# A change to a kernel

A Trainium2 kernel in raw Bass. Each change is traced through the code before it is run; then its result is given, and at the end why.

## The inputs

From the reference program:

~~~python
D_MODEL = 2048
BATCH = 1
SEQ = 256
DEPTH = 1
N_META = 16
BLOCK = 128
PAD = BLOCK - N_META
EPS = 1e-6
NEG = -1e30
FOX_HEADS = 8
FOX_HEAD_DIM = D_MODEL // 16
FOX_WIDTH = FOX_HEADS * FOX_HEAD_DIM
CONV_CH = D_MODEL // 2
CONV_K = 3
GLA_HEADS = 4
GLA_DK = D_MODEL // 16
GLA_DV = D_MODEL // 8
GLA_RANK = 16
GLA_TAU = 16.0
D_FF = D_MODEL * 11 // 4
MLP_CONV_K = 3
SPLIT_SIZES = (FOX_WIDTH, FOX_WIDTH, FOX_WIDTH, FOX_HEADS,
               CONV_CH, CONV_CH, CONV_CH,
               GLA_HEADS * GLA_DK, GLA_HEADS * GLA_DK, GLA_HEADS * GLA_DV, GLA_HEADS * GLA_DV, GLA_RANK,
               D_MODEL, D_MODEL, D_MODEL)
N_IN = sum(SPLIT_SIZES)
SPLIT_POINTS = tuple(sum(SPLIT_SIZES[:i + 1]) for i in range(len(SPLIT_SIZES) - 1))
FOX_F_START = 3 * FOX_WIDTH
kernel_name = 'hybrid_fox_shortconv_gla_block'
_drawn_inputs = setup_inputs
def setup_inputs(seed: int = 0) -> dict:
    key = jax.random.key(seed)
    ks = jax.random.split(key, 20)
    def nrm(k, shape, scale):
        return jax.random.normal(k, shape, jnp.float32) * scale
    w_in = nrm(ks[3], (DEPTH, D_MODEL, N_IN), D_MODEL ** -0.5)
    w_in = w_in.at[:, :, FOX_F_START:FOX_F_START + FOX_HEADS].multiply(0.1)
    return {
        'x': nrm(ks[0], (BATCH, SEQ, D_MODEL), 1.0),
        'meta_tokens': nrm(ks[1], (N_META, D_MODEL), 1.0),
        'norm1_g': 1.0 + nrm(ks[2], (DEPTH, D_MODEL), 0.1),
        'w_in': w_in,
        'fox_b_f': 3.0 + nrm(ks[4], (DEPTH, FOX_HEADS), 0.1),
        'gate_b': nrm(ks[5], (DEPTH, 3 * D_MODEL), 0.01),
        'conv_w': nrm(ks[6], (DEPTH, CONV_K, CONV_CH), CONV_K ** -0.5),
        'gla_w_g2': nrm(ks[7], (DEPTH, GLA_RANK, GLA_HEADS * GLA_DK), GLA_RANK ** -0.5),
        'gla_b_g': nrm(ks[8], (DEPTH, GLA_HEADS * GLA_DK), 0.1),
        'gla_norm_g': 1.0 + nrm(ks[9], (DEPTH, GLA_HEADS * GLA_DV), 0.1),
        'w_a_o': nrm(ks[10], (DEPTH, FOX_WIDTH, D_MODEL), FOX_WIDTH ** -0.5),
        'w_b_o': nrm(ks[11], (DEPTH, CONV_CH, D_MODEL), CONV_CH ** -0.5),
        'w_c_o': nrm(ks[12], (DEPTH, GLA_HEADS * GLA_DV, D_MODEL), (GLA_HEADS * GLA_DV) ** -0.5),
        'w_o': nrm(ks[13], (DEPTH, D_MODEL, D_MODEL), D_MODEL ** -0.5),
        'norm2_g': 1.0 + nrm(ks[14], (DEPTH, D_MODEL), 0.1),
        'w_up': nrm(ks[15], (DEPTH, D_MODEL, 2 * D_FF), D_MODEL ** -0.5),
        'mlp_conv_w': nrm(ks[16], (DEPTH, MLP_CONV_K, 2 * D_FF), MLP_CONV_K ** -0.5),
        'w_down': nrm(ks[17], (DEPTH, D_FF, D_MODEL), D_FF ** -0.5),
        'final_norm_g': 1.0 + nrm(ks[18], (D_MODEL,), 0.1),
    }
def setup_inputs(seed=0):
    import zlib
    import numpy as np
    out = dict(_drawn_inputs(seed))
    spreads = {}
    factors = {'fox_b_f': 50.656, 'gate_b': 24.155, 'gla_b_g': 4.522}
    for name, (base, spread) in spreads.items():
        noise = np.random.default_rng([zlib.crc32(name.encode()), seed]).standard_normal(out[name].shape)
        drawn = base * np.exp(spread * noise) if base else spread * noise
        out[name] = __import__('jax').numpy.asarray(drawn.astype(out[name].dtype))
    for name, factor in factors.items():
        out[name] = (out[name] * factor).astype(out[name].dtype)
    return out
~~~

## The kernel

This version passes the check below. Parts that the changes do not touch are left out, as marked.

~~~python
from contextlib import ExitStack
import concourse.bass as bass
from concourse import mybir
ALU = mybir.AluOpType
ACT = mybir.ActivationFunctionType
F32 = mybir.dt.float32
F32R = mybir.dt.float32r
AX_X = mybir.AxisListType.X
P = 128
EPS = 1e-6
NEG = -1e30
SLOTS = 4
LOOK = 3
KJ = 4
COLS = 256
DCOLS = 512
class Phase:
    def __init__(self, prev, trips, segments, double=()):
# ... lines 19 to 22 left out
        last = min(segments[-1], prev.segments[-1]) if prev else SLOTS
# ... lines 24 to 40 left out
def hybrid_layer(nc, x, meta_tokens, norm1_g, w_in, fox_b_f, gate_b, conv_w, gla_w_g2, gla_b_g,
                 gla_norm_g, w_a_o, w_b_o, w_c_o, w_o, norm2_g, w_up, mlp_conv_w, w_down,
                 final_norm_g, out):
    _, SEQ, D = x.shape
    META = meta_tokens.shape[0]
    T = META + SEQ
    KT = D // P
    FH = fox_b_f.shape[1]
    CONV_K, CH = conv_w.shape[1:]
    FW = w_a_o.shape[1]
    RANK, GK = gla_w_g2.shape[1:]
    GH = GK // P
# ... lines 53 to 56 left out
    Q0 = META - (CONV_K - 1)
    NQ = T - Q0
    QM = META - Q0
    C0 = Q0 - (CONV_K - 1)
    NC = T - C0
# ... lines 62 to 81 left out
    NWC, XC = 32, 256
    BR = Phase(None, GH, [4] * 9, double=(3,))
# ... lines 84 to 86 left out
    DN = Phase(UP, D // DCOLS // 2, [4] * 11)
    DK = KJ * COLS // DCOLS
    DQ = FT // DK
    BR_SET, BR_PER = (0, 0), (4, 4)
    SCQ, MXQ = 12, 24
    FS = T // 2
    NCV = CONV_K * CH // P
    GT_SET = tuple(BR_SET[s] + BR.trips * BR_PER[s] for s in range(2))
# ... lines 95 to 97 left out
    with ExitStack() as ctx:
        def sem(name):
            return ctx.enter_context(nc.semaphore(name))
        keep = ExitStack()
        def sb(name, shape, dt=F32, scope=None):
# ... lines 103 to 108 stand in the diff
        hi = sb("hi", [P, SLOTS, KJ * COLS], F32R)
        lo = sb("lo", [P, SLOTS, KJ * COLS], F32R)
        hT = sb("hT", [P, KT, T])
        par = sb("par", [P, 2 * KT + 3 * KT + 8 + GH])
        cvw = sb("cvw", [P, CONV_K, CH // P])
        mcw = sb("mcw", [P, CONV_K, 2 * FT])
        N2, GB, GN, BG = KT, 2 * KT, 5 * KT, 5 * KT + 8
        NPAR = BG + GH
        ones_r = sb("ones_r", [32 + FH, P], F32R)
        ident = sb("ident", [P, P])
# ... lines 119 to 128 left out
        bf = sb("bf", [FH, 1])
# ... lines 130 to 132 left out
        pro = ExitStack()
        xa = sb("xa", [P, XC], F32, pro)
        xb = sb("xb", [P, 2, D], F32, pro)
        prow = sb("prow", [P, 5, P], F32, pro)
        nw = sb("nw", [P, KT, NWC], F32, pro)
        nws = sb("nws", [P, KT, NWC], F32, pro)
        wg2 = sb("wg2", [P, GK], F32, pro)
        fsel = sb("fsel", [P, FH], F32, pro)
        msel = sb("msel", [P, META], F32, pro)
        diag = sb("diag", [P, T], F32, pro)
        nrw = sb("nrw", [P, T], F32, pro)
        fmin = sb("fmin", [FH, T], F32, pro)
# ... lines 145 to 152 stand in the diff
        bo_h = sb("bo_h", [P, 3, BKT, NQ], F32R, br_out)
        bo_l = sb("bo_l", [P, 3, BKT, NQ], F32R, br_out)
        brt = ExitStack()
        ball = sb("ball", [P, GH, T], F32, brt)
        crow = sb("crow", [FH, T], F32, brt)
        ctok = sb("ctok", [P, 2, FH], F32, brt)
        ctok0 = sb("ctok0", [QM, FH], F32, brt)
# ... lines 160 to 188 left out
        cc, ch = fv[:, :, 0:NC], fk[:, :, 0:NC]
# ... lines 190 to 223 left out
        NG = D // DCOLS
# ... lines 225 to 233 left out
        set_free = [sem("set0_free"), sem("set1_free")]
        vec = sem("vec")
        x_in = [sem(f"x_in{c}") for c in range(4)]
        xa_in, xa_ps, xa_copied, wg2_in = sem("xa_in"), sem("xa_ps"), sem("xa_copied"), sem("wg2_in")
        g1_in, g1_ps, g1_ok = sem("g1_in"), sem("g1_ps"), sem("g1_ok")
# ... lines 239 to 244 left out
        par_t, par_ok = sem("par_t"), sem("par_ok")
        xt_ps, xt_copied, x_squared = sem("xt_ps"), sem("xt_copied"), sem("x_squared")
        msum_ps, stat_inv, stat_root, diag_ready, rs1_ps, rs1_ready = (
            sem(n) for n in ("msum_ps", "stat_inv", "stat_root", "diag_ready", "rs1_ps", "rs1_ready"))
        sel_ready = sem("sel_ready")
        xg_hi, xg_lo = sem("xg_hi"), sem("xg_lo")
        narrow_ps, nrw_ready, f_abs = sem("narrow_ps"), sem("nrw_ready"), sem("f_abs")
        z_ps, z_abs, z_min, z_exp, z_log, f_log = (sem(n) for n in ("z_ps", "z_abs", "z_min", "z_exp", "z_log", "f_log"))
# ... lines 253 to 286 left out
        def subs(row):
            return row.rearrange("p (i t) -> p i t", t=SB)
        def chunks(row):
            return row[:, META:T].rearrange("p (c t) -> p c t", c=2)
        wi = w_in[0]
# ... lines 292 to 302 stand in the diff
                    sp.sem_inc(sp_turn, 1)
                s = ph.slot(q)
                sp.dma_start(panel(raw, s), w[k0 * P:(k0 + KJ) * P, bass.ds(col, COLS)].rearrange("(j p) n -> p j n", p=P)
# ... lines 306 to 311 stand in the diff
                    branch_panels(i, p_, col)
                    if i + p_ == 0:
                        for at, src, rows in ((N2, norm2_g[0], KT),
                                              (GB, gate_b[0], 3 * KT), (GN, gla_norm_g[0], 8), (BG, gla_b_g[0], GH)):
                            sp.dma_start(prow[at:at + rows, 0, :], src.rearrange("(a b) -> a b", b=P)).then_inc(par_in, 16)
                        sp.dma_start(prow[0:CONV_K * CH // P, 1, :],
                                     conv_w[0].rearrange("k (a b) -> (k a) b", b=P)).then_inc(par_in, 16)
                        sp.dma_start(bf[:], fox_b_f[0].rearrange("(a b) -> a b", b=1)).then_inc(small_in, 16)
                        sp.wait_ge(g1_ps, 1)
                        for k in range(CONV_K):
                            sp.dma_start(prow[0:2 * FT, 2 + k, :], mlp_conv_w[0, k].rearrange("(a b) -> a b", b=P)).then_inc(par_in, 16)
                for q in range(4):
                    sp.wait_ge(lo_ready, BR.before(i, 12 + q))
# ... lines 325 to 344 left out
            for i in range(DN.trips):
                for q in range(DN.n):
                    sp.wait_ge(lo_ready, DN.before(i, q))
                    k0, g = (q % DQ) * DK, 2 * i + q // DQ
                    if q % DQ == 0:
                        sp.sem_inc(sp_turn, 1)
# ... lines 351 to 353 left out
                    if i == 0 and q == SLOTS:
                        sp.wait_ge(set_free[1], DN_SET[1])
                        sp.dma_start(gf[:].rearrange("p g n -> p (g n)"), final_norm_g.partition_broadcast(P)).then_inc(gf_in, 16)
            for n, (g, b) in enumerate(((0, 0), (1, 0), (NG - 1, 0), (0, 1), (NG - 1, 1))):
                sp.wait_ge(y_scaled, n + 1)
                store(sp, g, b)
            sp.wait_ge(y_out, 2 * NG * 16)
        @block.gpsimd
        def _(pool):
            nc.gpsimd.memset(ident[:], 0.0).then_inc(const_set, 1)
# ... lines 364 to 368 left out
            nc.gpsimd.memset(wg2[:], 0.0).then_inc(narrow_zero, 1)
# ... lines 370 to 397 left out
            nc.gpsimd.dma_start(nw[:, :, 0:FH], wi[:, FOX_F:FOX_F + FH].rearrange("(k p) n -> p k n", p=P)).then_inc(narrow_in, 16)
            nc.gpsimd.dma_start(nw[:, :, FH:FH + RANK],
                                wi[:, GLA_LR:GLA_LR + RANK].rearrange("(k p) n -> p k n", p=P)).then_inc(narrow_in, 16)
            for j in range(4):
                nc.gpsimd.dma_start(wg2[NWC * j + FH:NWC * j + FH + RANK, :], gla_w_g2[0]).then_inc(wg2_in, 16)
            pool.wait_ge(narrow_in, 32)
            pool.wait_ge(g1_ok, 1)
            nc.gpsimd.tensor_tensor(nws[:], nw[:], g1[:].unsqueeze(2).broadcast_to([P, KT, NWC]), ALU.mult).then_inc(narrow_ok, 1)
# ... lines 406 to 411 left out
        def _(act):
            def round_panel(ph, i, q):
                s = ph.slot(q)
                act.wait_ge(landed[s], ph.landed(i, q))
                act.wait_ge(panel_used, ph.before(i, q))
                nc.scalar.copy(hi[:, s, :], raw[:, s, :]).then_inc(hi_ready, 1)
            def pair_done(ph, i, q):
                act.wait_ge(panel_used, ph.panel(i, q) + 1)
            act.sem_inc(hi_ready, SLOTS)
            act.wait_ge(const_set, 3)
# ... lines 422 to 477 stand in the diff
            def mixers(i, q):
                if q == 0:
                    act.wait_ge(b_ready, i + 1)
                    nc.scalar.activation(bh[:], ball[:, bass.ds(i, 1), :].rearrange("p a t -> p (a t)"),
                                         ACT.Copy, scale=1.0 / 16).then_inc(bh_ready, 1)
# ... lines 483 to 487 left out
                if q == 4:
                    act.wait_ge(off_sub, i + 1)
                    nc.scalar.activation(ql[:, :, META:T], ql[:, :, META:T], ACT.Abs)
                    nc.scalar.activation(ql[:, LV - 1, 0:META], ql[:, LV - 1, 0:META], ACT.Abs).then_inc(off_abs, 1)
# ... lines 492 to 495 left out
                if q == 8:
                    act.wait_ge(kd_ps, i + 1)
                    nc.scalar.copy(kdtok0[:], AUX[0][0:META, 0:P])
                    nc.scalar.copy(kdtok[:], AUX[0][:, P:2 * P]).then_inc(kdtok_ready, 1)
                if q == 11:
                    act.wait_ge(gv_ps, i + 1)
                    nc.scalar.copy(gvt[:].rearrange("p c v -> p (c v)"), AUX[2][:, 0:2 * DV])
                    nc.scalar.copy(gvt0[:], AUX[3][0:META, 0:DV]).then_inc(gvt_ready, 1)
                if q == 13:
                    act.wait_ge(st0_ps, i + 1)
                    nc.scalar.copy(state[:, 0, :], AUX[3][:, 0:DV]).then_inc(st0_ready, 1)
# ... lines 507 to 513 left out
                if q == 17:
                    act.wait_ge(vt_ps, i + 1)
                    nc.scalar.copy(vtok[:].rearrange("p c h d -> p (c h d)"), AUX[2])
                    nc.scalar.copy(vtok0[:].rearrange("p h d -> p (h d)"), AUX[1][0:META, 0:2 * P]).then_inc(vtok_ready, 1)
# ... lines 518 to 520 left out
                if q == 21:
                    act.wait_ge(ctok_ps, i + 1)
                    nc.scalar.copy(ctok[:].rearrange("p b h -> p (b h)"), AUX[2][:, 0:2 * FH])
                    nc.scalar.copy(ctok0[:], AUX[2][0:QM, 2 * FH:3 * FH]).then_inc(ctok_copied, 1)
                if q in (22, 23):
                    h = q - 22
                    act.wait_ge(smax_ready, i * 2 + (h + 1))
                    for rows, a, b, t in ((P, 0, T, 0), (P, T, T + META + P, 1), (QM, T + META + P, 432, 2)):
                        ins = nc.scalar.activation(sc[0:rows, h, a:b], sc[0:rows, h, a:b], ACT.Exp,
                                                   bias=nmax[0:rows, h, t:t + 1], accum_out=psum_row[0:rows, h, t:t + 1])
# ... lines 531 to 534 left out
                if q in (26, 28):
# ... lines 536 to 539 left out
                    nc.scalar.copy(pt[:], AUX[0][:, 0:384])
                    nc.scalar.copy(pt0[:], AUX[2][0:META, 0:2 * P + QM]).then_inc(pt_copied, 1)
                if q == 27:
                    act.wait_ge(oc_full, i + 1)
                    nc.scalar.copy(bo_h[:, 2, bass.ds(i * 2, 2), :], sil[:]).then_inc(oc_hi, 1)
                if q == 30:
                    act.wait_ge(pv_ps, i * 2 + 2)
# ... lines 547 to 553 stand in the diff
                        mixers(i, q - SCQ)
                    elif i > 0:
                        mixers(i - 1, q + MXQ)
                    if q == SCQ - 1:
                        act.wait_ge(ob_full, i + 1)
                        nc.scalar.copy(bo_h[:, 1, bass.ds(i * 2, 2), :], cy).then_inc(ob_hi, 1)
            def gate_trip(i, first):
                for q in range(GT.n):
                    round_panel(GT, i, q + LOOK)
# ... lines 563 to 566 left out
                    if q in (3, 7, 11):
                        g = q // 4
                        act.wait_ge(set_free[g % 2], i * 3 + (GT_SET[g % 2] + (1 + g // 2)))
                        for n in range(2):
                            ins = nc.scalar.activation(gate[:, g, n, :], gate[:, g, n, :], ACT.Sigmoid,
                                                       bias=par[:, bass.ds(i * 2 + (GB + g * KT + n), 1)])
                        ins.then_inc(gate_ready, 1)
                    if q == GT.n - 1:
                        act.wait_ge(mix_full, i + 1)
                        nc.scalar.copy(mix_h[:, bass.ds(i * 2, 2), :], mixf[:]).then_inc(mix_hi, 1)
# ... lines 577 to 579 left out
            with act.Fori(0, WO.trips) as i:
                for q in range(WO.n):
                    round_panel(WO, i, q + LOOK)
                    if q % 4 == 3:
                        pair = q // 4
                        act.wait_ge(set_free[pair], i + (WO_SET[pair] + 1))
                        nc.scalar.activation(osqm[:], hT[:, bass.ds(i * 4 + 2 * pair, 2), Q0:T], ACT.Square).then_inc(h2_squared, 1)
# ... lines 587 to 591 left out
            def up_trip(i, first):
                for q in range(UP.n):
# ... lines 594 to 600 left out
                    if q == UP.n - 1:
                        act.wait_ge(act_full, i + 1)
                        nc.scalar.copy(act_h[:, bass.ds(i * 2, 2), :], yu[:]).then_inc(act_hi, 1)
# ... lines 604 to 606 left out
            def down_trip(i):
                for q in range(DN.n):
# ... lines 609 to 618 left out
                    if q % DQ == DQ - 1 and g < NG - 1:
                        for b in range(2):
                            act.wait_ge(set_free[g % 2], DN_SET[g % 2] + 2 * (g // 2) + b + 1)
                            nc.scalar.activation(sq3[:, b, :], ybuf[:, g, b, :], ACT.Square,
                                                 accum_out=ysq[:, b, g:g + 1]).then_inc(y_squared, 1)
            for i in range(DN.trips):
                down_trip(i)
            def square_last(b):
                act.wait_ge(last_sum, b + 1)
                nc.scalar.activation(sq3[:, b, :], ybuf[:, NG - 1, b, :], ACT.Square,
                                     accum_out=ysq[:, b, NG - 1:NG]).then_inc(last_squared, 1)
# ... lines 630 to 649 left out
        def _(dve):
            chain = [0, 0, 0]
            def link(ins):
                chain[2] += 1
                ins.then_inc(vec, 1)
            def linked(i):
                dve.wait_ge(vec, i * chain[1] + (chain[0] + chain[2]))
# ... lines 657 to 665 left out
            def split_panel(ph, i, q):
                s = ph.slot(q)
                dve.wait_ge(hi_ready, ph.panel(i, q) + 1)
                nc.vector.tensor_tensor(lo[:, s, :], raw[:, s, :], hi[:, s, :].bitcast(F32),
                                        ALU.subtract).then_inc(lo_ready, 1)
            def pair_done(ph, i, q):
                dve.wait_ge(panel_used, ph.panel(i, q) + 1)
# ... lines 673 to 681 left out
            def evacuate(dst, ph, i, q, st, n, a=0):
                pair_done(ph, i, q)
                r = rs1[:, a:a + n].unsqueeze(1).broadcast_to([P, 2, n])
                nc.vector.tensor_tensor(dst, pset(st, n), r, ALU.mult).then_inc(set_free[st], 1)
# ... lines 686 to 689 left out
            nc.vector.tensor_reduce(fsel[:], ident[:].rearrange("p (j r) -> p r j", r=NWC)[:, 0:FH, :], AX_X, ALU.add).then_inc(sel_ready, 1)
            nc.vector.tensor_reduce(msel[:], ident[:].rearrange("p (c m) -> p m c", m=META), AX_X, ALU.add).then_inc(sel_ready, 1)
            nc.vector.memset(sst[:], 1.0)
            nc.vector.memset(psum_row[:], 1.0)
            nc.vector.memset(gqk[:, 0, 0:Q0], 0.0)
            link(nc.vector.memset(every[:], 0.0))
            linked(0)
            link(nc.vector.memset(subs(every[:])[:, :, 0:1], 1.0))
            dve.wait_ge(xa_ps, 1)
            for n in range(2):
# ... lines 700 to 734 stand in the diff
                    link(nc.vector.scalar_tensor_tensor(out=sst[:, 4, :], in0=sst[:, 4, :], scalar=-0.5, in1=sst[:, 0, :],
                                                        op0=ALU.mult, op1=ALU.mult))
                    linked(0)
                    link(nc.vector.scalar_tensor_tensor(out=sst[:, 2, :], in0=sst[:, 4, :], scalar=1.5, in1=sst[:, 2, :],
                                                        op0=ALU.add, op1=ALU.mult))
                    linked(0)
                    nc.vector.tensor_scalar(diag[:, 0:META], ident[:, 0:META], sst[:, 2, 2:3], None, ALU.mult)
# ... lines 742 to 764 stand in the diff
                    dve.wait_ge(z_log, 1)
                    for g in range(GH):
                        for a, b in ((0, META), (META, META + P), (META + P, T)):
                            ins = nc.vector.tensor_tensor_scan(ball[:, g, a:b], zall[:, g, a:b], lall[:, g, a:b], 0.0, ALU.add, ALU.subtract)
                        ins.then_inc(b_ready, 1)
# ... lines 770 to 773 left out
            def mixers(i, q):
# ... lines 775 to 777 left out
                if q == 14:
# ... lines 779 to 787 left out
                    nc.vector.tensor_tensor(cst[32:32 + FH], cneg[:], cst[0:FH].bitcast(F32), ALU.subtract).then_inc(cneg_ready, 1)
# ... lines 789 to 804 left out
                if q == 5:
                    dve.wait_ge(set_free[0], i * BR_PER[0] + (BR_SET[0] + 2))
# ... lines 807 to 889 left out
                if q == 24:
# ... lines 891 to 898 left out
                    dve.wait_ge(set_free[1], i * BR_PER[1] + (BR_SET[1] + 4))
# ... lines 900 to 916 left out
                if q == 3:
                    pair_done(BR, i, q + SCQ)
                    nc.vector.tensor_tensor(gqk[:, 1, :], ps[:, 1, 0:T], rs1[:], ALU.mult)
                    nc.vector.scalar_tensor_tensor(out=gqk[:, 0, Q0:T], in0=ps[:, 0, Q0:T], scalar=float(P) ** -0.5, in1=rs1[:, Q0:T],
                                                   op0=ALU.mult, op1=ALU.mult).then_inc(set_free[0], 1)
                if q == 19:
                    pair_done(BR, i, q + SCQ)
                    nc.vector.scalar_tensor_tensor(out=fq[:, :, Q0:T], in0=pset(0, NQ), scalar=float(P) ** -0.5,
                                                   in1=rs1[:, Q0:T].unsqueeze(1).broadcast_to([P, 2, NQ]),
                                                   op0=ALU.mult, op1=ALU.mult).then_inc(set_free[0], 1)
                if q in (7, 11, 15, 23):
# ... lines 928 to 936 stand in the diff
                    link(nc.vector.tensor_tensor(cc, cc, ch, ALU.mult))
                if q == 9:
                    linked(0)
                    for k in range(CONV_K):
                        for n in range(2):
                            tap = cvw[:, k, bass.ds(i * 2 + n, 1)]
                            if k == 0:
                                ins = nc.vector.tensor_scalar(cy[:, n, :], cc[:, n, 0:NQ], tap, None, ALU.mult)
# ... lines 945 to 949 left out
                if q == 10:
                    link(nc.vector.tensor_tensor(cy, cy, rs1[:, Q0:T].unsqueeze(1).broadcast_to([P, 2, NQ]), ALU.mult))
                    linked(0)
                if q == SCQ - 1:
                    pair_done(BR, i, q)
                    nc.vector.tensor_tensor(cy, cy, pset(2, NQ), ALU.mult).then_inc(ob_full, 1)
                    dve.wait_ge(ob_hi, i + 1)
                    nc.vector.tensor_tensor(bo_l[:, 1, bass.ds(i * 2, 2), :], cy,
# ... lines 958 to 964 stand in the diff
                        mixers(i, q - SCQ)
                    elif i > 0:
                        mixers(i - 1, q + MXQ)
                    if q < SCQ:
                        conv_branch(i, q)
            straight_done()
            def gate_trip(i, first):
                if not first:
                    trip(1)
                for q in range(GT.n):
# ... lines 975 to 980 left out
                    if q == 13:
                        dve.wait_ge(gate_ready, i * 3 + 1)
                        pair_done(GT, i, q)
                        nc.vector.tensor_tensor(mixf[:], pset(1, NQ), gate[:, 0], ALU.mult).then_inc(set_free[1], 1)
                    if q == 15:
                        dve.wait_ge(gate_ready, i * 3 + 2)
                        dve.wait_ge(set_free[1], i * 3 + (GT_SET[1] + 2))
                        pair_done(GT, i, q)
                        nc.vector.tensor_tensor(mixt[:], pset(0, NQ), gate[:, 1], ALU.mult).then_inc(set_free[0], 1)
                        dve.wait_ge(gate_ready, i * 3 + 3)
                        dve.wait_ge(set_free[0], i * 3 + (GT_SET[0] + 3))
                        link(nc.vector.tensor_tensor(mixf[:], mixf[:], mixt[:], ALU.add))
                        linked(0 if first else i)
                    if q == 17:
                        pair_done(GT, i, q)
                        nc.vector.tensor_tensor(mixt[:], pset(1, NQ), gate[:, 2], ALU.mult).then_inc(set_free[1], 1)
                        dve.wait_ge(set_free[1], i * 3 + (GT_SET[1] + 3))
                        nc.vector.tensor_tensor(mixf[:], mixf[:], mixt[:], ALU.add).then_inc(mix_full, 1)
# ... lines 999 to 1009 left out
            with dve.Fori(0, WO.trips) as i:
                for q in range(WO.n):
                    split_panel(WO, i, q + LOOK)
                    if q % 4 == 3:
                        pair = q // 4
                        at = bass.ds(i * 4 + 2 * pair, 2)
                        pair_done(WO, i, q)
                        nc.vector.tensor_tensor(hT[:, at, Q0:T], hT[:, at, Q0:T], pset(pair, NQ), ALU.add).then_inc(set_free[pair], 1)
                        dve.wait_ge(h2_squared, i * 2 + (pair + 1))
                        for n in range(2):
                            nc.vector.tensor_tensor(sqsum[:, 0:NQ], sqsum[:, 0:NQ], osqm[:, n, :], ALU.add).then_inc(h2sq_sum, 1)
# ... lines 1021 to 1077 left out
            def down_trip(i):
                for q in range(DN.n):
                    if not (i == DN.trips - 1 and q + LOOK >= DN.n):
                        split_panel(DN, i, q + LOOK)
                    if q % DQ == DQ - 1:
# ... lines 1083 to 1087 left out
                        for b in range(2):
                            nc.vector.tensor_tensor(ybuf[:, g, b, :], ybuf[:, g, b, :], ps[:, 2 * (g % 2) + b, :],
                                                    ALU.add).then_inc(set_free[g % 2], 1)
            for i in range(DN.trips):
                down_trip(i)
            def add_last(b):
                dve.wait_ge(last_ps, b + 1)
                part = ybuf[:, NG - 1, b, :]
                nc.vector.tensor_tensor(part, part, ps[:, 2 * ((NG - 1) % 2) + b, :], ALU.add).then_inc(last_sum, 1)
# ... lines 1097 to 1102 left out
            def refine_last(b):
# ... lines 1104 to 1109 left out
                nc.vector.scalar_tensor_tensor(out=tokst[:, 2, b:b + 1], in0=tokst[:, 3, b:b + 1], scalar=1.5,
                                               in1=tokst[:, 2, b:b + 1], op0=ALU.add, op1=ALU.mult).then_inc(fst_ready, 1)
# ... lines 1112 to 1130 left out
            scale_rows(NG - 1, 0)
            add_last(1)
            invert_last(1)
            refine_last(1)
            scale_rows(0, 1)
# ... lines 1136 to 1145 stand in the diff
                        mh, ml = (t[:, a:] for t in moving(j))
                        w_hi, w_lo = tiles(hi, s, j, m), tiles(lo, s, j, m)
                        nc.tensor.matmul(acc, w_hi, mh, start=first and j == 0, stop=False)
                        nc.tensor.matmul(acc, w_hi, ml, start=False, stop=False)
                        ins = nc.tensor.matmul(acc, w_lo, mh, start=False, stop=last and j == KJ - 1)
                ins.then_inc(panel_used, 1)
            def x_window(kt0, a, n):
                return lambda j: (xh[:, kt0 + j, a:a + n], xl[:, kt0 + j, a:a + n])
            pe.sem_inc(panel_used, SLOTS)
            pe.wait_ge(const_set, 3)
            def keep_warm(n, bank):
# ... lines 1157 to 1187 stand in the diff
                    nc.tensor.transpose(AUX[0][:, NPAR:NPAR + NCV], prow[0:NCV, 1, :], ident[0:NCV, 0:NCV])
                    for k in range(CONV_K):
# ... lines 1190 to 1214 stand in the diff
                    nc.tensor.transpose(AUX[0][0:META, 0:P], kd[:, 0:META], ident[:])
                    nc.tensor.transpose(AUX[0][:, P:2 * P], kd[:, META:META + P], ident[:]).then_inc(kd_ps, 1)
                if q == 8:
                    pe.wait_ge(off_ready, i + 1)
                    for n, bank, at, skip in ((1, 1, 0, 0), (0, 1, 2 * P, 64), (2, 2, 0, 0), (3, 2, 2 * P, 0)):
                        for c in range(2):
                            tok = META + c * P
                            w = P - skip
# ... lines 1223 to 1226 left out
                if q == 10:
                    pe.wait_ge(off_masked, i + 1)
                    pe.wait_ge(set_free[1], i * BR_PER[1] + (BR_SET[1] + 2))
# ... lines 1230 to 1245 left out
            def gla_output(i):
# ... lines 1247 to 1249 left out
                for e in range(2):
                    o = AUX[1 + 2 * e]
                    cols = slice(e * P, (e + 1) * P)
# ... lines 1253 to 1258 left out
            def fox_scores(i):
                pe.wait_ge(set_free[0], i * BR_PER[0] + (BR_SET[0] + 4))
                pe.wait_ge(set_free[1], i * BR_PER[1] + (BR_SET[1] + 3))
                pe.wait_ge(cneg_ready, i + 1)
                pe.wait_ge(vtok_ready, i + 1)
                for h in range(2):
# ... lines 1265 to 1268 left out
                    at = T + META + P
# ... lines 1270 to 1276 left out
            def fox_transposes(i, h):
# ... lines 1278 to 1288 left out
                nc.tensor.transpose(AUX[2][0:META, 2 * P:2 * P + QM], sc[0:QM, h, t1 + META + P:t1 + 2 * META + P],
                                    ident[0:QM, 0:QM]).then_inc(pt_ps, 1)
            def fox_output(i, h):
# ... lines 1292 to 1298 left out
                nc.tensor.matmul(o[:, Q0:META], vtok0[:, h, :], pt0[:, 2 * P:2 * P + QM], start=True, stop=True).then_inc(pv_ps, 1)
            def mixers(i, q):
# ... lines 1301 to 1306 left out
                if q == 16:
                    pe.wait_ge(go_copied, i + 1)
                    pe.wait_ge(set_free[0], i * BR_PER[0] + (BR_SET[0] + 3))
# ... lines 1310 to 1324 left out
            window = [(C0, NC), (C0, NC), (Q0, NQ)] + [(0, T)] * 4 + [(Q0, NQ)] * 2
            for i in range(BR.trips):
                for q in range(BR.n):
                    pair = q // 4
                    st = (0, 1, 2, 0, 1, 0, 1, 0, 1)[pair]
                    before = (0, 0, 0, 1, 1, 2, 2, 3, 3)[pair]
                    if q % 4 == 0 and pair != 2 and i + before > 0:
                        pe.wait_ge(set_free[st], i * BR_PER[st] + (BR_SET[st] + before))
# ... lines 1333 to 1344 stand in the diff
                        mixers(i, q - SCQ)
                    elif i > 0:
                        mixers(i - 1, q + MXQ)
            def gate_trip(i, first):
                for q in range(GT.n):
                    if q < 12:
                        g, kq = q // 4, q % 4
                        st, before = g % 2, g // 2
                        mv = x_window(kq * KJ, Q0, NQ)
                        last = 3
                    else:
                        g, kq = (q - 12) // 2, q % 2
                        st, before = (g + 1) % 2, 1 + (g + 1) // 2
                        mv = (lambda g, k0: lambda j: (bo_h[:, g, k0 + j, :], bo_l[:, g, k0 + j, :]))(g, kq * KJ)
                        last = 1
                    if kq == 0:
                        pe.wait_ge(set_free[st], i * 3 + (GT_SET[st] + before))
                    if first and q == 12:
                        pe.wait_ge(oa_lo, BR.trips)
# ... lines 1364 to 1369 left out
            with pe.Fori(0, WO.trips) as i:
                for q in range(WO.n):
                    st, kq = q // 4, q % 4
                    if kq == 0:
                        pe.wait_ge(set_free[st], i + WO_SET[st])
# ... lines 1375 to 1377 left out
            def up_trip(i, first):
                for q in range(UP.n):
                    st, kq = q // 4, q % 4
                    if kq == 0:
                        pe.wait_ge(set_free[st], i + UP_SET[st])
# ... lines 1383 to 1385 left out
                    if first and q == 1:
                        pe.wait_ge(h2sq_sum, KT)
# ... lines 1388 to 1391 left out
            def down_rows(i, q, b):
                s, st = DN.slot(q), (i * 2 + q // DQ) % 2
                for j in range(DK):
                    kt = (q % DQ) * DK + j
# ... lines 1396 to 1401 left out
            def down_trip(i):
                for q in range(DN.n - SLOTS if i == DN.trips - 1 else DN.n):
                    g, kq = 2 * i + q // DQ, q % DQ
                    st = g % 2
# ... lines 1406 to 1446 left out
~~~

## The check

Each version is built for the chip and then run in the instruction-level simulator with its race detector on. The run must end, and the outputs must be finite and agree with the reference within bounds. A version can fail by a data race, a semaphore race, a deadlock, NaN or inf, wrong values, a read of memory that it has not written, or a refusal by the build. The simulator fills memory that was never written with NaN and refuses most reads of bytes that still belong to an earlier tile.

## Change 1, to the kernel above

~~~diff
--- before.py
+++ after.py
@@ -103,6 +103,7 @@
             return (scope or keep).enter_context(nc.sbuf_tensor(name, shape, dt))
         ps = ctx.enter_context(nc.psum_tensor("ps", [P, 8, 512], F32))
         AUX = [ps[:, 4 + b, :] for b in range(4)]
+        ZB = [ps[:, 0, :], AUX[1], ps[:, 1, :], AUX[3]]
         def pset(s, n):
             return ps[:, 4:7:2, 0:n] if s == 2 else ps[:, 2 * s:2 * s + 2, 0:n]
         raw = sb("raw", [P, SLOTS, KJ * COLS])
@@ -145,8 +146,8 @@
         flog = sb("flog", [FH, T], F32, pro)
         zall = sb("zall", [P, GH, T], F32, pro)
         lall = sb("lall", [P, GH, T], F32, pro)
-        xsq = sb("xsq", [P, 2, 512], F32, pro)
-        ssq = sb("ssq", [P, 9], F32, pro)
+        xsq = sb("xsq", [P, D], F32, pro)
+        ssq = sb("ssq", [P, 3], F32, pro)
         sst = sb("sst", [P, 5, 3], F32, pro)
         pro.close()
         br_out = ExitStack()
@@ -292,11 +293,12 @@
         block = ctx.enter_context(nc.Block())
         @block.sync
         def _(sp):
+            def load_input(c):
+                cols = slice(c * KJ * P, (c + 1) * KJ * P)
+                sp.dma_start(xb[:, :, cols], x[0, :, cols].rearrange("(b p) n -> p b n", p=P)).then_inc(x_in[c], 16)
+            load_input(0)
             sp.dma_start(prow[0:KT, 4, :], norm1_g[0].rearrange("(a b) -> a b", b=P)).then_inc(g1_in, 16)
             sp.dma_start(xa[:], meta_tokens.rearrange("m (c n) -> c m n", n=XC)).then_inc(xa_in, 16)
-            for c in range(4):
-                cols = slice(c * KJ * P, (c + 1) * KJ * P)
-                sp.dma_start(xb[:, :, cols], x[0, :, cols].rearrange("(b p) n -> p b n", p=P)).then_inc(x_in[c], 16)
             def load(ph, i, q, w, k0, col):
                 sp.wait_ge(lo_ready, ph.before(i, q))
                 if k0 == 0:
@@ -306,6 +308,8 @@
                              ).then_inc(landed[s], 16)
             def branch_panels(i, p_, col):
                 for q in range(4):
+                    if i + p_ == 0 and q:
+                        load_input(q)
                     load(BR, i, 4 * p_ + q, wi, q * KJ, i * COLS + col)
             for i in range(BR.trips):
                 for p_, col in enumerate((SC_C, SC_H, SC_B)):
@@ -422,56 +426,58 @@
             nc.scalar.activation(warm[:], ones[:, 0:1], ACT.Sqrt)
             act.wait_ge(g1_ps, 1)
             nc.scalar.copy(g1[:], ps[:, 2, 0:KT]).then_inc(g1_ok, 1)
-            act.wait_ge(g1_ok, 1)
-            def square_input(c):
-                act.wait_ge(x_in[c], 16)
-                for b in range(2):
-                    if c:
-                        act.wait_ge(x_squared, 2 * c + b - 1)
-                    nc.scalar.activation(xsq[:, b, :], xb[:, b, c * 512:(c + 1) * 512], ACT.Square,
-                                         accum_out=ssq[:, 4 * b + c:4 * b + c + 1]).then_inc(x_squared, 1)
+            act.wait_ge(xa_in, 16)
+            nc.scalar.activation(xsq[:, 0:XC], xa[:], ACT.Square, accum_out=ssq[:, 2:3]).then_inc(x_squared, 1)
+            def square_input(b):
+                act.wait_ge(x_squared, b + 1)
+                nc.scalar.activation(xsq[:], xb[:, b, :], ACT.Square, accum_out=ssq[:, b:b + 1]).then_inc(x_squared, 1)
+            def copy_input(pair):
+                act.wait_ge(xt_ps, pair + 1)
+                nc.scalar.copy(hT[:, 2 * pair:2 * pair + 2, META:T], AUX[pair % 4].rearrange("p (k t) -> p k t", k=2)
+                               ).then_inc(xt_copied, 1)
             def round_input(pair):
                 act.wait_ge(xt_copied, pair + 1)
                 for kt in (2 * pair, 2 * pair + 1):
                     ins = nc.scalar.activation(xh[:, kt, :], hT[:, kt, :], ACT.Copy, scale=g1[:, kt:kt + 1])
                 ins.then_inc(xg_hi, 1)
+            act.wait_ge(g1_ok, 1)
+            act.wait_ge(xa_copied, 1)
             for c in range(4):
-                square_input(c)
-                if c == 0:
-                    act.wait_ge(xa_copied, 1)
+                copy_input(2 * c)
+                copy_input(2 * c + 1)
                 round_input(2 * c)
                 round_input(2 * c + 1)
-                if c:
-                    round_panel(BR, 0, c - 1)
-            act.wait_ge(xa_in, 16)
-            act.wait_ge(x_squared, 7)
-            nc.scalar.activation(xsq[:, 0, 0:XC], xa[:], ACT.Square, accum_out=ssq[:, 8:9]).then_inc(x_squared, 1)
+                round_panel(BR, 0, c)
+            for c in range(4):
+                act.wait_ge(x_in[c], 16)
             def first_branch(q):
-                if q == 0:
+                if q in (1, 2):
+                    square_input(q - 1)
+                if q == 3:
                     act.wait_ge(stat_inv, 1)
                     nc.scalar.activation(sst[:, 2, :], sst[:, 1, :], ACT.Sqrt).then_inc(stat_root, 1)
-                if q == 2:
+                if q == 5:
                     act.wait_ge(par_t, 1)
                     nc.scalar.copy(par[:, N2:], AUX[0][:, N2:NPAR])
                     nc.scalar.copy(cvw[:].rearrange("p k a -> p (k a)"), AUX[0][:, NPAR:NPAR + NCV])
                     nc.scalar.copy(mcw[:].rearrange("p k a -> p (k a)"), AUX[0][:, NPAR + NCV:NPAR + NCV + CONV_K * 2 * FT]
                                    ).then_inc(par_ok, 1)
                     act.wait_ge(par_ok, 1)
-                if q == 5:
+                if q == 7:
                     act.wait_ge(small_in, 16)
                     act.wait_ge(z_min, 1)
                     for n in range(2):
-                        ins = nc.scalar.activation(flog[:, n * FS:(n + 1) * FS], AUX[n][0:FH, T:T + FS], ACT.Abs, bias=bf[:, 0:1])
+                        ins = nc.scalar.activation(flog[:, n * FS:(n + 1) * FS], ZB[n][0:FH, T:T + FS], ACT.Abs, bias=bf[:, 0:1])
                     ins.then_inc(f_abs, 1)
                     for g in range(GH):
-                        ins = nc.scalar.activation(lall[:, g, :], AUX[g][:, 0:T], ACT.Abs, bias=par[:, BG + g:BG + g + 1])
+                        ins = nc.scalar.activation(lall[:, g, :], ZB[g][:, 0:T], ACT.Abs, bias=par[:, BG + g:BG + g + 1])
                     ins.then_inc(z_abs, 1)
-                if q == 6:
+                if q == 8:
                     act.wait_ge(f_abs, 1)
                     nc.scalar.activation(flog[:], flog[:], ACT.Exp, scale=-1.0)
                     act.wait_ge(z_abs, 1)
                     nc.scalar.activation(lall[:], lall[:], ACT.Exp, scale=-1.0).then_inc(z_exp, 1)
-                if q == 7:
+                if q == 9:
                     act.wait_ge(z_exp, 1)
                     nc.scalar.activation(flog[:], flog[:], ACT.Ln, bias=ones[0:FH, 0:1]).then_inc(f_log, 1)
                     nc.scalar.activation(lall[:], lall[:], ACT.Ln, bias=ones[:, 0:1]).then_inc(z_log, 1)
@@ -547,7 +553,8 @@
                     nc.scalar.copy(bo_h[:, 0, bass.ds(i * 2, 2), :], ps[:, 5:8:2, Q0:T]).then_inc(oa_hi, 1)
             for i in range(BR.trips):
                 for q in range(BR.n):
-                    round_panel(BR, i, q + LOOK)
+                    if i + q > 0:
+                        round_panel(BR, i, q + LOOK)
                     if i == 0 and q < SCQ:
                         first_branch(q)
                     if q >= SCQ:
@@ -700,35 +707,28 @@
                 ins = nc.vector.tensor_copy(hT[:, n:KT:2, 0:META],
                                             ps[:, 1, n * P:(n + 1) * P].rearrange("p (c m) -> p c m", m=META))
             ins.then_inc(xa_copied, 1)
-            def copy_input(pair):
-                dve.wait_ge(xt_ps, pair + 1)
-                at = 4 + 2 * (pair % 2)
-                nc.vector.tensor_copy(hT[:, 2 * pair:2 * pair + 2, META:T], ps[:, at:at + 2, 0:SEQ]).then_inc(xt_copied, 1)
             def split_input(pair):
                 dve.wait_ge(xg_hi, pair + 1)
                 for kt in (2 * pair, 2 * pair + 1):
                     ins = nc.vector.scalar_tensor_tensor(out=xl[:, kt, :], in0=hT[:, kt, :], scalar=g1[:, kt:kt + 1],
                                                          in1=xh[:, kt, :].bitcast(F32), op0=ALU.mult, op1=ALU.subtract)
                 ins.then_inc(xg_lo, 1)
-            copy_input(0)
-            for pair in range(1, KT // 2):
-                copy_input(pair)
-                split_input(pair - 1)
-                if pair in (5, 7):
-                    split_panel(BR, 0, (pair - 5) // 2)
-            split_input(KT // 2 - 1)
-            split_panel(BR, 0, 2)
-            def first_branch(q):
-                if q == 0:
-                    dve.wait_ge(x_squared, 9)
-                    link(nc.vector.tensor_reduce(sst[:, 3, 0:2], ssq[:, 0:8].rearrange("p (b c) -> p b c", b=2), AX_X, ALU.add))
+            for c in range(4):
+                split_input(2 * c)
+                split_input(2 * c + 1)
+                split_panel(BR, 0, c)
+                if c == 0:
                     dve.wait_ge(msum_ps, 1)
                     link(nc.vector.tensor_copy(sst[0:META, 3, 2:3], ps[0:META, 3, 0:1]))
-                    linked(0)
-                    link(nc.vector.tensor_scalar(sst[:, 0, :], sst[:, 3, :], 1.0 / D, EPS, ALU.mult, ALU.add))
+            def first_branch(q):
+                if q == 2:
+                    linked(0)
+                    dve.wait_ge(x_squared, 3)
+                    link(nc.vector.tensor_scalar(sst[:, 0, 0:2], ssq[:, 0:2], 1.0 / D, EPS, ALU.mult, ALU.add))
+                    link(nc.vector.tensor_scalar(sst[:, 0, 2:3], sst[:, 3, 2:3], 1.0 / D, EPS, ALU.mult, ALU.add))
                     linked(0)
                     nc.vector.reciprocal(sst[:, 1, :], sst[:, 0, :]).then_inc(stat_inv, 1)
-                if q == 1:
+                if q == 3:
                     dve.wait_ge(stat_root, 1)
                     link(nc.vector.tensor_tensor(sst[:, 4, :], sst[:, 2, :], sst[:, 2, :], ALU.mult))
                     linked(0)
@@ -742,23 +742,23 @@
                     for b in range(2):
                         ins = nc.vector.tensor_scalar(diag[:, META + b * P:META + (b + 1) * P], ident[:], sst[:, 2, b:b + 1], None, ALU.mult)
                     ins.then_inc(diag_ready, 1)
-                if q == 2:
+                if q == 4:
                     dve.wait_ge(rs1_ps, 1)
                     nc.vector.tensor_copy(rs1[:], AUX[3][:, 0:T]).then_inc(rs1_ready, 1)
                     dve.wait_ge(rs1_ready, 1)
-                if q == 4:
+                if q == 5:
                     dve.wait_ge(narrow_ps, 1)
                     nc.vector.tensor_tensor(nrw[:], AUX[1][:, 0:T], rs1[:], ALU.mult).then_inc(nrw_ready, 1)
-                if q == 5:
+                if q == 6:
                     dve.wait_ge(z_ps, 2)
                     dve.wait_ge(small_in, 16)
                     for n in range(2):
-                        nc.vector.tensor_scalar(fmin[:, n * FS:(n + 1) * FS], AUX[n][0:FH, T:T + FS], bf[:, 0:1], 0.0, ALU.add, ALU.min)
+                        nc.vector.tensor_scalar(fmin[:, n * FS:(n + 1) * FS], ZB[n][0:FH, T:T + FS], bf[:, 0:1], 0.0, ALU.add, ALU.min)
                     for g in range(GH):
                         dve.wait_ge(z_ps, g + 1)
-                        ins = nc.vector.tensor_scalar(zall[:, g, :], AUX[g][:, 0:T], par[:, BG + g:BG + g + 1], 0.0, ALU.add, ALU.min)
+                        ins = nc.vector.tensor_scalar(zall[:, g, :], ZB[g][:, 0:T], par[:, BG + g:BG + g + 1], 0.0, ALU.add, ALU.min)
                     ins.then_inc(z_min, 1)
-                if q == 8:
+                if q == 10:
                     dve.wait_ge(z_min, 1)
                     dve.wait_ge(f_log, 1)
                     nc.vector.tensor_tensor_scan(crow[:], fmin[:], flog[:], 0.0, ALU.add, ALU.subtract).then_inc(c_ready, 1)
@@ -928,9 +928,10 @@
                     dst, a, n = {7: (gv[:], 0, T), 11: (fv[:], 0, T), 15: (fk[:], 0, T), 23: (gr, Q0, NQ)}[q]
                     evacuate(dst, BR, i, q + SCQ, (q // 4) % 2, n, a)
             def conv_branch(i, q):
-                if q in (3, 7):
-                    dst = cc if q == 3 else ch
-                    evacuate(dst, BR, i, q, q // 4, NC, C0)
+                if q == (3 if i else 4):
+                    evacuate(cc, BR, i, 3, 0, NC, C0)
+                if q == 7:
+                    evacuate(ch, BR, i, 7, 1, NC, C0)
                 if q == 8:
                     dve.wait_ge(set_free[1], i * BR_PER[1] + (BR_SET[1] + 1))
                     dve.wait_ge(set_free[0], i * BR_PER[0] + (BR_SET[0] + 1))
@@ -958,7 +959,8 @@
                                             bo_h[:, 1, bass.ds(i * 2, 2), :].bitcast(F32), ALU.subtract).then_inc(bo_lo, 1)
             for i in range(BR.trips):
                 for q in range(BR.n):
-                    split_panel(BR, i, q + LOOK)
+                    if i + q > 0:
+                        split_panel(BR, i, q + LOOK)
                     if i == 0 and q < SCQ:
                         first_branch(q)
                     if q >= SCQ:
@@ -1136,10 +1138,12 @@
             scale_rows(NG - 1, 1)
         @block.tensor
         def _(pe):
-            def use_panel(ph, i, q, st, moving, n, first, last, skip=0):
+            def use_panel(ph, i, q, st, moving, n, first, last, skip=0, between=None):
                 pe.wait_ge(lo_ready, ph.panel(i, q) + 1)
                 s = ph.slot(q)
                 for m in range(2):
+                    if m and between:
+                        between()
                     a = 0 if m else skip
                     acc = pset(st, n)[:, m, a:]
                     for j in range(KJ):
@@ -1157,31 +1161,31 @@
                 for _ in range(n):
                     nc.tensor.matmul(ps[:, bank, 0:P], ident[:], ident[:], start=True, stop=True)
             keep_warm(8, 3)
+            def input_chunk(c):
+                pe.wait_ge(x_in[c], 16)
+                for pair in (2 * c, 2 * c + 1):
+                    if pair >= 4:
+                        pe.wait_ge(xt_copied, pair - 3)
+                    for n in range(2):
+                        cols = slice((2 * pair + n) * P, (2 * pair + n + 1) * P)
+                        for b in range(2):
+                            ins = nc.tensor.transpose(AUX[pair % 4][:, n * SEQ + b * P:n * SEQ + (b + 1) * P], xb[:, b, cols], ident[:])
+                    ins.then_inc(xt_ps, 1)
+            input_chunk(0)
             pe.wait_ge(g1_in, 16)
             nc.tensor.transpose(ps[:, 2, 0:KT], prow[0:KT, 4, :], ident[0:KT, 0:KT]).then_inc(g1_ps, 1)
             pe.wait_ge(xa_in, 16)
             for n in range(2):
                 ins = nc.tensor.transpose(ps[:, 1, n * P:(n + 1) * P], xa[:, n * P:(n + 1) * P], ident[:])
             ins.then_inc(xa_ps, 1)
-            keep_warm(4, 3)
-            for pair in range(KT // 2):
-                if pair % 2 == 0:
-                    pe.wait_ge(x_in[pair // 2], 16)
-                if pair >= 2:
-                    pe.wait_ge(xt_copied, pair - 1)
-                for kt in (2 * pair, 2 * pair + 1):
-                    cols = slice(kt * P, (kt + 1) * P)
-                    for b in range(2):
-                        ins = nc.tensor.transpose(AUX[kt % 4][:, b * P:(b + 1) * P], xb[:, b, cols], ident[:])
-                ins.then_inc(xt_ps, 1)
-                keep_warm(3, 3)
-            keep_warm(4, 3)
+            keep_warm(8, 3)
+            pe.wait_ge(x_squared, 1)
+            pe.wait_ge(sel_ready, 2)
+            nc.tensor.matmul(ps[0:META, 3, 0:1], msel[:], ssq[:, 2:3], start=True, stop=True).then_inc(msum_ps, 1)
+            input_chunk(1)
+            keep_warm(3, 2)
             def first_branch(q):
-                if q == 0:
-                    pe.wait_ge(x_squared, 9)
-                    pe.wait_ge(sel_ready, 2)
-                    nc.tensor.matmul(ps[0:META, 3, 0:1], msel[:], ssq[:, 8:9], start=True, stop=True).then_inc(msum_ps, 1)
-                if q == 1:
+                if q == 4:
                     pe.wait_ge(par_in, 128)
                     pe.wait_ge(xt_copied, KT // 2)
                     nc.tensor.transpose(AUX[0][:, 0:NPAR], prow[0:NPAR, 0, :], ident[0:NPAR, 0:NPAR])
@@ -1190,25 +1194,25 @@
                         at = NPAR + NCV + k * 2 * FT
                         ins = nc.tensor.transpose(AUX[0][:, at:at + 2 * FT], prow[0:2 * FT, 2 + k, :], ident[0:2 * FT, 0:2 * FT])
                     ins.then_inc(par_t, 1)
-                if q == 2:
+                if q == 5:
                     pe.wait_ge(diag_ready, 1)
                     nc.tensor.matmul(AUX[3][:, 0:T], ones[:], diag[:], start=True, stop=True).then_inc(rs1_ps, 1)
-                if q == 3:
+                if q == 5:
                     pe.wait_ge(narrow_ok, 1)
                     for k in range(KT // 4):
                         for j in range(4):
                             ins = nc.tensor.matmul(AUX[1][NWC * j:NWC * (j + 1), 0:T], nws[:, 4 * j + k, :], hT[:, 4 * j + k, :],
                                                    start=k == 0, stop=k == KT // 4 - 1, tile_position=(0, NWC * j))
                     ins.then_inc(narrow_ps, 1)
-                if q == 4:
+                if q == 6:
                     pe.wait_ge(nrw_ready, 1)
                     pe.wait_ge(wg2_in, 64)
                     pe.wait_ge(rs1_ready, 1)
-                    pe.wait_ge(par_ok, 1)
+                    pe.wait_ge(set_free[0], 1)
                     for n in range(2):
-                        nc.tensor.matmul(AUX[n][0:FH, T:T + FS], fsel[:], nrw[:, n * FS:(n + 1) * FS], start=True, stop=True)
+                        nc.tensor.matmul(ZB[n][0:FH, T:T + FS], fsel[:], nrw[:, n * FS:(n + 1) * FS], start=True, stop=True)
                     for g in range(GH):
-                        nc.tensor.matmul(AUX[g][:, 0:T], wg2[:, g * P:(g + 1) * P], nrw[:], start=True, stop=True).then_inc(z_ps, 1)
+                        nc.tensor.matmul(ZB[g][:, 0:T], wg2[:, g * P:(g + 1) * P], nrw[:], start=True, stop=True).then_inc(z_ps, 1)
             def gla_state_parts(i, q):
                 if q == 7:
                     pe.wait_ge(kd_ready, i + 1)
@@ -1333,12 +1337,15 @@
                     if i == 0 and pair == 0:
                         pe.wait_ge(xg_lo, 2 * (q + 1))
                     if i == 0 and q == 8:
+                        pe.wait_ge(par_ok, 1)
+                    if i == 0 and q == 12:
                         pe.wait_ge(z_abs, 1)
                         pe.wait_ge(z_min, 1)
                     if i > 0 and q == 8:
                         pe.wait_ge(oa_lo, i)
                     a, n = window[pair]
-                    use_panel(BR, i, q, st, x_window((q % 4) * KJ, a, n), n, q % 4 == 0, q % 4 == 3, Q0 if pair == 3 else 0)
+                    between = (lambda c: lambda: input_chunk(c))(q + 2) if i == 0 and q < 2 else None
+                    use_panel(BR, i, q, st, x_window((q % 4) * KJ, a, n), n, q % 4 == 0, q % 4 == 3, Q0 if pair == 3 else 0, between)
                     if i == 0 and q < SCQ:
                         first_branch(q)
                     if q >= SCQ:
~~~

### Trace

1. The diff, hunk by hunk.
- `ZB` names banks 0, 5, 1, 7.
- `xsq` becomes [P, D], `ssq` [P, 3].
- Sync loads x chunk 0 first, and chunks 1 to 3 before panels 1 to 3.
- ACT squares `xa` and whole rows of `xb`, takes over `copy_input`, and rounds panels 0 to 3 up front. Its `first_branch` steps move to q 1, 2, 3, 5, 7, 8, 9.
- DVE splits all inputs and panels 0 to 3 up front. Its steps move to q 2, 3, 4, 5, 6, 10, and `cc` is evacuated at q=4 on trip 0.
- PE gains `input_chunk` and `between`. `msum` moves to the prologue, the other steps move to q 4, 5, 5, 6, and z goes into `ZB`. The `par_ok` wait moves to q=8 and the z waits to q=12.

2. Space and aliasing. `pro` closes before `br_out` opens, so they overlap. In bytes, the prologue buffers end: xa 1024, xb 17408, prow 19968, nw 22016, nws 24064, wg2 26112, fsel 26144, msel 26208, diag 27296, nrw 28384, fmin 29472, flog 30560, zall 34912, lall 39264, xsq 47456, ssq and sst about 47530. `bo_h` takes 3*8*258*4 = 24768, and `bo_l` ends at 49536. `xsq` growth stays inside `bo_l`, below `ball`, so the later-allocated buffers define the peak as far as shown.

3. Do early writes to `bo_h` or `bo_l` hit live prologue data? At q=11 ACT writes `bo_h[:, 1]` at 8256 to 10320, inside `xb`. ACT's own squares at q 1, 2 and PE's transposes (ACT waited `xt_ps` 8) are finished. DVE writes `bo_l[:, 1]` at 33024 to 35088, over zall and lall. The scans reading them now run at q=10 on the same DVE queue, and `link(cy...)` with `linked(0)` after them at q=10 waits for a later completion. The `xsq` area belongs to `bo_l[:, 2]`, written only in mixers.

4. Input chunks on PE. Pairs 0 to 3 go to banks 4 to 7 without a wait. Pair 4 waits `xt_copied` 1, pair 7 waits 4, so each bank has been copied. Columns n*256 + b*128 fill 512, and ACT's view [P, 2, 256] matches `META:T`. In use_panel(0), m=0 is finished in bank 0 when `input_chunk(2)` runs, and m=1 then starts in bank 1; transposes clear bits only in banks 4 to 7.

5. Deadlock in the prologue? PE does chunk 0, g1, xa, msum, chunk 1. msum needs `x_squared` 1, which ACT gives after `xa_in`, before any chunk wait. ACT c=0 needs `xt_ps` 2 and `xa_copied`; c=1 needs 4; both precede PE q=0. PE q=0 waits `xg_lo` 2 and panel 0, then issues chunk 2, enabling ACT c=2. PE q=1 waits `xg_lo` 4 and issues chunk 3, enabling c=3. DVE's `msum_ps` wait at c=0 is already served. Sync's x chunks precede their panels, and the first four panels fill empty slots. No cycle.

6. Prologue banks. `keep_warm(3, 2)` overwrites bank 2, which ACT reads for g1. PE has waited `x_squared` 1, whose instruction follows the g1 copy on ACT's strict FIFO. Bank 3 after msum is next written at q=4, behind the split of panel 4, which DVE issues after the msum copy. Bank 1 (xa) is next written at q=0, behind DVE's split of panel 0.

7. Statistics. `ssq[:, 2:3]` is written before msum reads it. DVE q=2 waits `x_squared` 3, covering columns 0 and 1. `sst[:, 3, 2:3]` beyond META comes from the memset to 1.0, which precedes the `link`/`linked(0)` on `every`. ACT waited all four `x_in` before squaring `xb`; chained waits at 1 and 2 order the `xsq` rewrites.

8. Trip 0 middle. ACT q=2 rounds panel 5 (needs panel 1 used), then square 1. DVE q=2 gives `stat_inv`, ACT q=3 `stat_root`, DVE q=3 `diag_ready`. PE q=5 gives `rs1_ps`, needing panels 4 and 5, split by DVE at q 1, 2. DVE q=4 copies rs1, waits `rs1_ready`, evacuates cc: `set_free[0]` = 1. DVE q=5 splits panel 8 (ACT q=5, panel 4 used), then nrw. PE q=6 has everything. DVE q=6 splits panel 9 (panel 5 used), then z. ACT q=7 rounds panel 10 (panel 6 used, before PE's z step), then waits `z_min`. The chain ends.

9. Removed wait: PE no longer waits `par_ok` before z, yet DVE reads `par[:, BG + g]` at q=6 behind only `z_ps` and `small_in`. Is par written? DVE q=6 first runs `split_panel(BR, 0, 9)`, which waits `hi_ready` for panel 9. ACT issues that round at q=6, after `act.wait_ge(par_ok, 1)` at q=5. The order therefore survives through `hi_ready`.

10. z banks. Banks 0 and 1 are released by `set_free[0]` 1; bank 5 by `nrw_ready`; bank 7 by `rs1_ready`. DVE reads bank g only after `z_ps` g+1; fmin in banks 0 and 5 follows `z_ps` 2. ACT reads after `z_min`. Meanwhile PE uses banks 2, 3 (q=7) and 4, 6 (q 8 to 11); bank 4's par data is guarded by `par_ok` at q=8. Bank 0 is reused at q=12 behind `z_abs` and `z_min`.

11. Bank 4 and the par transposes: PE q=4 waits `par_in` 128 = 8 DMAs of 16 and `xt_copied` 8. Narrow at q=5 reads hT, covered by the same wait. Of the loads, Sync's `g1_ps` wait needs only chunk 0 and g1.

12. Counts. Skipping the look-ahead at i+q = 0 balances the fourth prologue panel on ACT and DVE. `set_free[0]` still gets one increment for cc, only later; conv q=8 waits for 1. Scans at q=10 precede mixers at q=12, where `b_ready` is needed. Lines hiding other Pool waits are left out.

13. Weighing: no fault was found. The riskiest access is DVE's read of `par` at q=6, closed by the `hi_ready` wait of panel 9; next is `keep_warm(3, 2)`, closed by `pe.wait_ge(x_squared, 1)`. The forecast is a pass.

Verdict before the run: it passes the check (chance of passing: 86 in 100).

### Result

The version passed the check. It also gave the right result on a Trainium2 chip.

## Why change 1 passed

A near version failed with a data race:

~~~text
PsumBankConflict: PSUM bank conflict (core 0): DVE READ(ps) and the earlier PE WRITE(ps) both use PSUM bank 1, partitions 0-31, and nothing orders them: the earlier instruction is PE instruction #250 and engine DVE is only synchronized with PE instructions through #249.
Prior Instruction I-4642 :  PE Matmult out=[dt.float32@ps_set+512:[[4096, 128], [1, 272]]] in=[dt.float32@nrw_set:[[272, 128], [1, 272]], dt.float32@wg2_set+256:[[512, 128], [1, 128]]] start_tensor_calc=True stop_tensor_calc=True tile_size=(128, 128) tile_position=(0, 0)  update:S[z_ps]++1
[cut]
~~~

From that version to this one:

~~~diff
--- before.py
+++ after.py
@@ -468,5 +468,5 @@
                     act.wait_ge(z_min, 1)
                     for n in range(2):
-                        ins = nc.scalar.activation(flog[:, n * FS:(n + 1) * FS], ZB[2 * n][0:FH, T:T + FS], ACT.Abs, bias=bf[:, 0:1])
+                        ins = nc.scalar.activation(flog[:, n * FS:(n + 1) * FS], ZB[n][0:FH, T:T + FS], ACT.Abs, bias=bf[:, 0:1])
                     ins.then_inc(f_abs, 1)
                     for g in range(GH):
@@ -754,5 +754,5 @@
                     dve.wait_ge(small_in, 16)
                     for n in range(2):
-                        nc.vector.tensor_scalar(fmin[:, n * FS:(n + 1) * FS], ZB[2 * n][0:FH, T:T + FS], bf[:, 0:1], 0.0, ALU.add, ALU.min)
+                        nc.vector.tensor_scalar(fmin[:, n * FS:(n + 1) * FS], ZB[n][0:FH, T:T + FS], bf[:, 0:1], 0.0, ALU.add, ALU.min)
                     for g in range(GH):
                         dve.wait_ge(z_ps, g + 1)
@@ -1211,5 +1211,5 @@
                     pe.wait_ge(set_free[0], 1)
                     for n in range(2):
-                        nc.tensor.matmul(ZB[2 * n][0:FH, T:T + FS], fsel[:], nrw[:, n * FS:(n + 1) * FS], start=True, stop=True)
+                        nc.tensor.matmul(ZB[n][0:FH, T:T + FS], fsel[:], nrw[:, n * FS:(n + 1) * FS], start=True, stop=True)
                     for g in range(GH):
                         nc.tensor.matmul(ZB[g][:, 0:T], wg2[:, g * P:(g + 1) * P], nrw[:], start=True, stop=True).then_inc(z_ps, 1)
~~~

The easiest place to break was DVE's read of the fox gate columns while PE is still filling the gate banks. `ZB` is banks 0, 5, 1, 7. PE's g loop writes one bank per trip and raises `z_ps` each time. DVE waits `z_ps` 2 before the two `fmin` reads, which covers g = 0 and 1 only. With `ZB[n]` these reads are in banks 0 and 5, the banks of exactly those two matmuls.

The near version used `ZB[2 * n]`, so its second read was in bank 1. PE #250 writes `ps_set+512` (bank 1) from `wg2_set+256`, so it is g = 2, the matmul that raises `z_ps` to 3. DVE was synchronized only through #249, g = 1. The columns differ (`T:T + FS` against `0:T`), but the bank is shared. The deciding rule comes from the message and from the Trainium skill's PSUM page: two engines' accesses to one bank and quadrant must be ordered, whatever the columns. ACT's matching reads were safe in both versions, because they wait `z_min`, which follows `z_ps` 4. The near version's effect on a chip was not run; the skill page describes a collision error and wrong read data.

The trace in hindsight. Step 10 decided it: "fmin in banks 0 and 5 follows `z_ps` 2". The closing step named other accesses as riskiest.

Step 3 is false in "The `xsq` area belongs to `bo_l[:, 2]`". By step 2's layout `xsq` spans 39264 to 47456 and `bo_l[:, 2]` starts at 24768 + 16512 = 41280. The first 2016 bytes lie in `bo_l[:, 1]`, within trip 3's 39216 to 41280, long after the squares, so no harm follows.

The layout in steps 2 and 3 rests partly on left-out lines, such as the value of `BKT`. The passes settle the doubts over removed `par_ok` and `keep_warm(3, 2)` for these runs.

To carry over. When matmul outputs move to other PSUM banks and a reader waits on a counted semaphore, check that the count covers every later write to the bank and quadrant it reads that nothing else orders with that read, including writes to other columns of that bank.
